# A change to a kernel

A Trainium2 kernel in raw Bass. Each change is traced through the code before it is run; then its result is given, and at the end why.

## The inputs

From the reference program:

~~~python
D_MODEL = 1024
BATCH = 1
SEQ = 1024
DEPTH = 1
CHUNK = 64
PLE_DIM = 256
EPS = 1e-6
A_HEADS = 8
A_HEAD_DIM = 64
A_WIDTH = A_HEADS * A_HEAD_DIM
A_LOOKBACK = 8
A_BAND = A_LOOKBACK + 1
REL_CLIP = 128
N_REL = 2 * REL_CLIP + 1
B_HEADS = 4
B_KEY_DIM = 128
B_VAL_DIM = 128
B_QK_WIDTH = B_HEADS * B_KEY_DIM
B_V_WIDTH = B_HEADS * B_VAL_DIM
CONV_WIDTH = 4
B_CONV_CH = 2 * B_QK_WIDTH + B_V_WIDTH
D_FF = ((8 * D_MODEL // 3 + 255) // 256) * 256
N_BRANCH = 2
SPLIT_A = 3 * A_WIDTH
SPLIT_CONV = SPLIT_A + B_CONV_CH
SPLIT_Z = SPLIT_CONV + B_V_WIDTH
SPLIT_BETA = SPLIT_Z + B_HEADS
SPLIT_DECAY = SPLIT_BETA + B_HEADS
D_IN = SPLIT_DECAY + N_BRANCH * D_MODEL
kernel_name = "hybrid_chunked_attn_gated_deltanet_block"
_drawn_inputs = setup_inputs
def setup_inputs(seed: int = 0) -> dict:
    key = jax.random.key(seed)
    ks = jax.random.split(key, 24)
    f32 = jnp.float32
    def nrm(k, shape, scale):
        return jax.random.normal(k, shape, f32) * scale
    def gain(k, shape):
        return 1.0 + 0.1 * jax.random.normal(k, shape, f32)
    x = jax.random.normal(ks[0], (BATCH, SEQ, D_MODEL), f32)
    p = jax.random.normal(ks[1], (DEPTH, BATCH, SEQ, PLE_DIM), f32)
    g_mix = gain(ks[2], (DEPTH, D_MODEL))
    w_in = nrm(ks[3], (DEPTH, D_MODEL, D_IN), D_MODEL ** -0.5)
    conv_w = nrm(ks[4], (DEPTH, CONV_WIDTH, B_CONV_CH), CONV_WIDTH ** -0.5)
    a_log = jnp.log(jax.random.uniform(ks[5], (DEPTH, B_HEADS), f32, 1.0, 16.0))
    dt = jnp.exp(jax.random.uniform(ks[6], (DEPTH, B_HEADS), f32,
                                    np.log(1e-3), np.log(1e-1)))
    dt_bias = dt + jnp.log(-jnp.expm1(-dt))
    rel_bias = nrm(ks[7], (DEPTH, A_HEADS, N_REL), 0.1)
    w_onorm = gain(ks[8], (DEPTH, B_VAL_DIM))
    w_branch_a = nrm(ks[9], (DEPTH, A_WIDTH, D_MODEL), A_WIDTH ** -0.5)
    w_branch_b = nrm(ks[10], (DEPTH, B_V_WIDTH, D_MODEL), B_V_WIDTH ** -0.5)
    w_out = nrm(ks[11], (DEPTH, D_MODEL, D_MODEL), D_MODEL ** -0.5)
    g_ffn = gain(ks[12], (DEPTH, D_MODEL))
    w_gate_up = nrm(ks[13], (DEPTH, D_MODEL, 2 * D_FF), D_MODEL ** -0.5)
    w_down = nrm(ks[14], (DEPTH, D_FF, D_MODEL), D_FF ** -0.5)
    g_ple = gain(ks[15], (DEPTH, D_MODEL))
    w_ple_gate = nrm(ks[16], (DEPTH, D_MODEL, D_MODEL), D_MODEL ** -0.5)
    w_ple_proj = nrm(ks[17], (DEPTH, PLE_DIM, D_MODEL), PLE_DIM ** -0.5)
    g_final = gain(ks[18], (D_MODEL,))
    return {"x": x, "p": p, "g_mix": g_mix, "w_in": w_in, "conv_w": conv_w,
            "a_log": a_log, "dt_bias": dt_bias, "rel_bias": rel_bias, "w_onorm": w_onorm,
            "w_branch_a": w_branch_a, "w_branch_b": w_branch_b, "w_out": w_out,
            "g_ffn": g_ffn, "w_gate_up": w_gate_up, "w_down": w_down,
            "g_ple": g_ple, "w_ple_gate": w_ple_gate, "w_ple_proj": w_ple_proj,
            "g_final": g_final}
def setup_inputs(seed=0):
    import zlib
    import numpy as np
    out = dict(_drawn_inputs(seed))
    spreads = {}
    factors = {'rel_bias': 8.0, 'g_ple': 3.601}
    for name, (base, spread) in spreads.items():
        noise = np.random.default_rng([zlib.crc32(name.encode()), seed]).standard_normal(out[name].shape)
        drawn = base * np.exp(spread * noise) if base else spread * noise
        out[name] = __import__('jax').numpy.asarray(drawn.astype(out[name].dtype))
    for name, factor in factors.items():
        out[name] = (out[name] * factor).astype(out[name].dtype)
    return out
~~~

## The kernel

This version passes the check below. Parts that the changes do not touch are left out, as marked.

~~~python
import numpy as np
import concourse.bass as bass
from concourse import mybir
from contextlib import ExitStack
S, D, P = 1024, 1024, 128
KT = D // P
HALF = 512
TOK_TILES = S // P
CHUNK = 64
A_HEADS, A_DIM, LOOKBACK, REL_CLIP = 8, 64, 8, 128
PAIRS = A_HEADS // 2
WINDOW = 5 * P
B_HEADS, B_DIM = 4, 128
CONV = 4
D_FF = 2816
GROUPS = D_FF // (2 * P)
# ... lines 17 to 22 left out
N_CONST = C_QKS + 12
P_GMIX, P_GFFN, P_GPLE, P_GFIN, P_CONV = 0, 8, 16, 24, 32
P_ONORM = P_CONV + 12 * CONV
P_ALOG, P_DTB = P_ONORM + 1, P_ONORM + 5
N_PARAM = P_ONORM + 9
# ... lines 28 to 36 stand in the diff
FILL_A = (4, 3, 3, 3, 3, 3, 3, 3, 2, 2, 2, 2, 2, 2, 2, 2, 2, 2, 3)
JOB_F = JOB_O + 8
JOB_T = JOB_F + 4 + 12 * (GROUPS - 1)
JOB_P = JOB_T + 8
def ffn_jobs(i):
    if isinstance(i, int) and i == 0:
# ... lines 43 to 48 stand in the diff
def hybrid_block(nc, x_t, p_t, blocks, consts_d, params_d, bias_d, out_t, spill):
    f32, f32r = mybir.dt.float32, mybir.dt.float32r
# ... lines 51 to 53 left out
    with ctx:
        BASE = 16512
        K = 1024
        def at(name, shape, dt, offset):
            return nc.alloc_sbuf_tensor_at(name, shape, dt, offset=BASE + offset)
        def sem(name):
            return ctx.enter_context(nc.semaphore(name))
# ... lines 61 to 66 left out
        dw_hi = [at(f"dw_hi{g}", [P, 2, S], f32r, 32 * K * g + 16 * K) for g in range(2)]
        dw_lo = [at(f"dw_lo{g}", [P, 2, S], f32r, 32 * K * g + 24 * K) for g in range(2)]
# ... lines 69 to 76 left out
        x_sb = at("x_sb", [P, 8, S], f32, 128 * K)
# ... lines 78 to 80 left out
        consts = at("consts", [P, N_CONST], f32, 184 * K)
        params = at("params", [P, N_PARAM], f32, 190 * K)
        rstd = at("rstd", [P, S], f32, 191 * K)
        tmp = [at(f"tmp{n}", [P, HALF], f32, 195 * K + 2 * K * n) for n in range(6)]
# ... lines 85 to 96 left out
        sumsq2 = at("sumsq2", [P, S], f32, 203 * K)
# ... lines 98 to 119 left out
        bd_rows = at("bd_rows", [8, S], f32, 195 * K)
# ... lines 121 to 146 left out
        acc = [ctx.enter_context(nc.psum_tensor(f"acc{n}", [P, HALF], f32)) for n in range(2)]
# ... lines 148 to 153 left out
            return t[:, c:c + HALF]
        def bank4(n):
# ... lines 156 to 161 stand in the diff
        acc_read = [sem(f"acc_read{s}") for s in range(2)]
        norm_hi, norm_lo, sq_made, sq_added, stat_ready, rstd_ready = sems(
            "norm_hi norm_lo sq_made sq_added stat_ready rstd_ready")
# ... lines 165 to 176 left out
        spilled = [sem(f"spilled{s}") for s in range(2)]
        gates_loaded = [sem(f"gates_loaded{s}") for s in range(2)]
# ... lines 179 to 182 left out
        o_sq, o_sum, o_ln, o_inv, o_normed, z_silu, yb_made, yb_h, yb_l = sems(
# ... lines 184 to 202 left out
        def num(n):
            return Num(None, 0, n)
        def tile_job(t, c):
            return num(JOB_A + 1 + c + 2 * t) if isinstance(t, int) else Num(t, 2, JOB_A + 1 + c)
        def lin(reg, step, base):
            return base if reg is None else reg * step + base
        def flat(t):
            return t[:, :, :].rearrange("p a b -> p (a b)")
# ... lines 211 to 217 stand in the diff
                act.wait_ge(acc_ready, free)
            nc.scalar.activation(dst, raw[n.parity][:, :], ACT.Copy).then_inc(hi_made, 1)
        def split_lo(pool, n, dst, hi):
            pool.wait_ge(hi_made, (n + 1).value)
            nc.gpsimd.tensor_tensor(dst, raw[n.parity][:, :], hi.bitcast(f32), ALU.subtract).then_inc(lo_made, 1)
        def fetch_hi(act, n, free):
            split_hi(act, n, flat(w_hi[n.parity]), free)
        def fetch_lo(pool, n):
            split_lo(pool, n, flat(w_lo[n.parity]), flat(w_hi[n.parity]))
# ... lines 227 to 229 left out
        def fetch_down_lo(pool, n, g):
            for r in range(2):
                split_lo(pool, n + r, dw_lo[g][:, r, :], dw_hi[g][:, r, :])
        def project(pe, job, w, src, ks, block_no=None, source_wait=None, between=None):
            for half in range(2):
                project_half(pe, job, w, src, ks, half, half, block_no if half == 0 else None,
                             source_wait if half == 0 else None)
                if half == 0 and between is not None:
                    between()
        def project_half(pe, job, w, src, ks, bank_no, half, block_no=None, source_wait=None):
            if block_no is not None:
                pe.wait_ge(lo_made, (block_no + 1).value)
            if not (isinstance(job, int) and job == 0):
                pe.wait_ge(acc_read[bank_no], job)
            for n, (kw, kx) in enumerate(ks):
                if source_wait is not None:
                    source_wait(n)
                for a, b in ((0, 0), (0, 1), (1, 0)):
                    last = nc.tensor.matmul(acc[bank_no][:, :], w[a](kw), src[b][:, kx, half_of(half)],
                                            start=(n == 0 and a == b), stop=(n == len(ks) - 1 and a == 1))
            last.then_inc(acc_ready, 1)
        def fill(pe, jobs, cut):
            for s in range(*cut):
                n, half, k = jobs[s // 16], s % 16 // 8, s % 8
                if s % 16 == 0:
                    pe.wait_ge(lo_made, (n + 1).value)
                if k == 0:
                    pe.wait_ge(acc_read[half], n.value)
                for a, b in ((w_hi, h_hi), (w_hi, h_lo), (w_lo, h_hi)):
                    last = nc.tensor.matmul(acc[half][:, :], a[n.parity][:, k, :], b[:, k, half_of(half)],
                                            start=(k == 0 and b is h_hi and a is w_hi), stop=(k == 7 and a is w_lo))
                if k == 7:
                    last.then_inc(acc_ready, 1)
        def spills(jobs):
            return jobs * 16 + 16
        def stage_out(dve, n, half):
            dve.wait_ge(spilled[n.parity], spills((n + -JOB_A).turn))
            job_done(dve, n.value, half)
            nc.vector.tensor_tensor(stage[n.parity][:, half_of(half)], acc[half][:, :], rstd[:, half_of(half)],
                                    ALU.mult).then_inc(acc_read[half], 1)
        def ring(n):
            return (lambda k: w_hi[n.parity][:, k, :]), (lambda k: w_lo[n.parity][:, k, :])
        def down_w(g, j):
            return (lambda r: dw_hi[g][:, r, j * P:(j + 1) * P]), (lambda r: dw_lo[g][:, r, j * P:(j + 1) * P])
        ALL = [(k, k) for k in range(8)]
        hx, h2x, mgx = (h_hi, h_lo), (h2_hi, h2_lo), (mg_hi, mg_lo)
        def job_done(eng, job, half):
            eng.wait_ge(acc_ready, job * 2 + (half + 1))
        def evacuated(eng, job, half):
            eng.wait_ge(acc_read[half], job + 1)
# ... lines 280 to 283 left out
        def stat_rstd(act, n, scratch):
            act.wait_ge(stat_ready, n)
            nc.scalar.activation(scratch[:, :], pair_a[:, :], ACT.Ln, bias=eps_col, scale=1.0 / D)
            act.drain()
            nc.scalar.activation(rstd[:, :], scratch[:, :], ACT.Exp, scale=-0.5).then_inc(rstd_ready, 1)
        def residual_hi(act, job, j, half, gcol, count):
            act.wait_ge(acc_read[half], job + 1)
            nc.scalar.activation(h2_hi[:, j, half_of(half)], x_sb[:, j, half_of(half)], ACT.Copy,
                                 scale=params[:, gcol + j:gcol + j + 1]).then_inc(norm_hi, 1)
# ... lines 293 to 301 stand in the diff
                                           params[:, gcol + j:gcol + j + 1],
                                           h2_hi[:, j, half_of(half)].bitcast(f32), ALU.mult, ALU.subtract
                                           ).then_inc(norm_lo, 1)
        def add_squares(pool, j, half, count):
# ... lines 306 to 315 stand in the diff
        HALF_STEP = [[e >= 8 * (h + 1) for s, e in fill_a].index(True) for h in range(6)]
        HALF_PLACE = [[e >= 8 * (h + 1) for s, e in fill_b].index(True) for h in range(4)]
# ... lines 318 to 327 stand in the diff
                sp.dma_start(raw[s][:, :], src).then_inc(raw_loaded[s], 16)
            def store(n):
                for half in range(2):
                    sp.wait_ge(acc_read[half], (n + 1).value)
                dst = spill[ds((n + -JOB_A).value, 1)].rearrange("a p n -> (a p) n")
                sp.dma_start(dst, stage[n.parity][:, :]).then_inc(spilled[n.parity], 16)
# ... lines 334 to 343 left out
            if N_BLK % 2:
                sp.wait_ge(lo_made, N_BLK - 2)
                sp.dma_start(raw[(N_BLK - 1) % 2][:, :], blocks[N_BLK - 1]).then_inc(raw_loaded[(N_BLK - 1) % 2], 16)
            for m in range(16):
                cols = half_of(m // 8)
                sp.wait_ge(out_made, m + 1)
                sp.dma_start(out_t[m % 8, :, cols], out_sb[:, m % 8, cols]).then_inc(out_stored, 16)
            sp.wait_ge(out_stored, 16 * 16)
        @block.gpsimd
        def _(pool):
# ... lines 354 to 404 left out
            def merge(i, ahead):
                for q in range(2):
                    fetch_lo(pool, Num(i, 2, BLK_M + q + 1))
                    if ahead:
                        pool.wait_ge(acc_read[1], i * 4 + (JOB_M + 2 * q + 2))
                        for c in range(2):
                            load(gate_sb[q][c], i * 4 + (20 + 2 * q + c), gates_loaded[q])
            with pool.Fori(0, 3) as i:
                merge(i, True)
            for q in range(2):
                fetch_lo(pool, num(BLK_M + 6 + q + 1))
            for j in range(8):
# ... lines 417 to 431 stand in the diff
                            g.tensor_tensor(tmp[half][:, :], tmp[half][:, :], rstd[:, half_of(half)],
                                            ALU.mult).then_inc(f_scaled, 1)
            group(0, None, 0, 0)
            with pool.Fori(0, 4) as i:
# ... lines 436 to 455 stand in the diff
                    g.tensor_copy(sumsq2[:, half], tmp[m % 2][:, :]).then_inc(sq_added, 1)
                else:
                    pool.wait_ge(sq_added, 32 + m)
                    g.tensor_tensor(sumsq2[:, half], sumsq2[:, half], tmp[m % 2][:, :], ALU.add).then_inc(sq_added, 1)
        @block.scalar
        def _(act):
# ... lines 462 to 479 stand in the diff
                idx = n.value
                act.wait_ge(l2_sum, idx + 1)
                A(lnb[:, :], (pair_a, pair_b)[n.parity][:, :], ACT.Ln, bias=eps_col).then_inc(l2_ln, 1)
                act.drain()
# ... lines 484 to 494 stand in the diff
                if sq_job:
                    act.drain()
                    A(sqv[(n + -5).parity][:, :], mixb[:, (n + -1).value, :], ACT.Square).then_inc(l2_sq, 1)
            fetch_hi(act, num(2), 2)
            for j in range(1, 6):
                conv_step(num(j), j > 4, False)
                if j == 2:
# ... lines 502 to 504 left out
                    act.drain()
# ... lines 506 to 509 left out
            act.drain()
            act.wait_ge(gc_ready, 1)
            A(gam[:, :], one[1][:, 0:32], ACT.Exp)
            A(neg_gc[:, :], one[1][:, 0:32], ACT.Copy, scale=-1.0).then_inc(gc_read, 1)
# ... lines 514 to 524 stand in the diff
                tok = ds(t * P, P)
                settle(act)
                A(kn[:, :, :], mixb[:, 4:8, tok], ACT.Copy).then_inc(tiles_in, 1)
# ... lines 528 to 566 left out
            act.drain()
            for c in (0, 2):
# ... lines 569 to 575 left out
                act.drain()
# ... lines 577 to 580 left out
                act.drain()
# ... lines 582 to 616 left out
            A(z_sb[3][:, :], z_sb[3][:, :], ACT.Silu).then_inc(z_silu, 1)
            act.wait_ge(oa_ready, 64)
# ... lines 619 to 627 stand in the diff
                    A(gate_sb[q][c][:, :], gate_sb[q][c][:, :], ACT.Sigmoid).then_inc(gate_sig, 1)
            def merge(i, q, ahead=True):
                n, j = Num(None if isinstance(i, int) else i, 2, BLK_M + q + (2 * i if isinstance(i, int) else 0)), i * 2 + q
                fetch_hi(act, n + 1, i * 8 + (2 * JOB_M + 4 * q))
                if ahead:
                    sigmoids(1 - q, i * 32 + (32 + 32 * q))
                for half in range(2):
                    act.wait_ge(merged_made, j * 2 + (half + 1))
# ... lines 636 to 641 stand in the diff
            merge(3, 0)
            merge(3, 1, False)
            act.wait_ge(acc_read[1], JOB_O)
            for k in range(4, 8):
                act.dma_start(x_sb[:, k, :], x_t[k]).then_inc(x_loaded[k], 16)
            for j in range(8):
                n = BLK_O + j
                fetch_hi(act, num(n + 1), 2 * (JOB_O + j))
                for half in range(2):
# ... lines 651 to 657 stand in the diff
                    before = ffn_jobs(i - 1)[0] if i else [0, 0, 0, JOB_O + 7]
                    down_free = 2 * (ffn_jobs(i - 1)[0][3] + 3) if i > 1 else 2 * JOB_F
                else:
                    jobs = [reg * (12 * step) + v for v in ffn_jobs(i)[0]]
                    before = [None, None, None, reg * (12 * step) + (ffn_jobs(i)[0][0] - 3)]
                    down_free = reg * (24 * step) + 2 * ffn_jobs(i)[0][0]
                for c in range(4):
                    free = before[3] if c == 0 else jobs[c - 1]
                    if c < 3:
                        if i or c:
# ... lines 668 to 675 stand in the diff
                            A(tmp[half][:, :], tmp[half][:, :], ACT.Silu).then_inc(f_silu, 1)
                        else:
                            evacuated(act, jobs[c], half)
                            A(hid_hi[gpar][:, c // 2, half_of(half)], tmp[2 + half][:, :], ACT.Copy
                              ).then_inc(f_hi, 1)
            group(0, None, 0, 0)
            with act.Fori(0, 4) as i:
# ... lines 683 to 701 stand in the diff
                A(sumsq2[:, half_of(half)], pair_a[:, half_of(half)], ACT.Ln, bias=eps_col, scale=1.0 / D)
                act.drain()
# ... lines 704 to 710 stand in the diff
                act.wait_ge(sq_added, 31 + m)
                A(tmp[m % 2][:, :], x_sb[:, m % 8, half_of(m // 8)], ACT.Square).then_inc(sq_made, 1)
                if m == 8:
                    final_rstd(0)
            final_rstd(1)
        @block.vector
# ... lines 717 to 728 stand in the diff
                if k == 0:
                    V.tensor_copy(sumsq[:, :], sq[0][:, :]).then_inc(sq0_added, 1)
                else:
                    TTs(sumsq[:, :], sumsq[:, :], sq[k % 2][:, :], ALU.add).then_inc(sq0_added, 1)
            def l2_scale(idx, job):
                dve.wait_ge(l2_inv, idx + 1)
                STT(mixb[:, job, :], mixb[:, job, :], consts[:, ds(C_QKS + job, 1)] if not isinstance(job, int)
                    else consts[:, C_QKS + job:C_QKS + job + 1], inv_l2[:, :], ALU.mult, ALU.mult).then_inc(l2_done, 1)
            def conv_step(n, scale_prev):
                j = n.value
                dve.drain()
                for half in range(2):
                    job_done(dve, j, half)
                    TTs(convin[:, 3 + half * HALF:3 + (half + 1) * HALF], acc[half][:, :], rstd[:, half_of(half)],
                        ALU.mult).then_inc(acc_read[half], 1)
                for w in range(CONV):
                    col = P_CONV + w - CONV + (j * CONV)
                    tap = params[:, col:col + 1] if isinstance(col, int) else params[:, ds(col, 1)]
                    dve.drain()
                    if w == 0:
                        if not (isinstance(j, int) and j < 3):
                            dve.wait_ge(silu_done, (n + -2).value)
                        last = TS(conv[n.parity][:, :], convin[:, 0:S], tap, None, ALU.mult)
                    else:
                        last = STT(conv[n.parity][:, :], convin[:, w:w + S], tap, conv[n.parity][:, :], ALU.mult, ALU.add)
# ... lines 754 to 764 stand in the diff
                    dve.drain()
                    dve.wait_ge(bd_ready, 1)
                    V.tensor_copy(gates8[:, :, :], one[0][:, 0:64].rearrange("p (t c) -> p t c", t=8))
                    dve.drain()
                    TTs(gates8[:, :, 4:8], gates8[:, :, 4:8],
                        params[:, P_DTB:P_DTB + 4].unsqueeze(1).to_broadcast([P, 8, 4]), ALU.add)
                    dve.drain()
# ... lines 772 to 775 left out
                    dve.drain()
                    TTs(gates8[:, :, 4:8], gates8[:, :, 4:8], b4, ALU.max).then_inc(bd_scaled, 1)
                if j == 3:
# ... lines 779 to 781 left out
                    dve.drain()
                    V.reciprocal(beta[:, :], beta[:, :])
                    dve.wait_ge(neg_a_made, 1)
                    STT(g4, g4, -1.0, neg_a[:, :].unsqueeze(1).to_broadcast([P, 8, 4]), ALU.mult, ALU.mult).then_inc(g_made, 1)
            for s in range(2):
                V.memset(stage[s][:, 0:1], 0.0).then_inc(spilled[s], 16)
# ... lines 788 to 790 left out
            dve.drain()
            TTs(gdiff[:, :], gdiff[:, :], one[1][:, 0:32], ALU.subtract).then_inc(gc_made, 1)
# ... lines 793 to 799 left out
            V.memset(state[:, :, :], 0.0).then_inc(state_made, 1)
# ... lines 801 to 803 left out
            def tile_log(t):
                TTs(gb[:, :, :], heads(ones), column(g_log, t), ALU.mult).then_inc(gb_made, 1)
# ... lines 806 to 872 left out
            with dve.Fori(0, 2) as i:
                for q in range(2):
                    p = i * 2 + q
                    dve.wait_ge(bias_loaded[q], i * 32 + 32)
                    for u in range(19):
                        b, base = u % 2, p * 16
                        if u < 16:
# ... lines 880 to 883 left out
                            STT(sc[b][:, :width], pair_a[:, :width], A_DIM ** -0.5,
                                biast[q][u % 2][:, WINDOW - width:], ALU.mult, ALU.add).then_inc(sc_read, 1)
                            dve.drain()
                            V.tensor_reduce(nmax[:, b:b + 1], sc[b][:, :width], AX.X, ALU.max, negate=True
                                            ).then_inc(max_made, 1)
                        if 2 <= u < 18:
# ... lines 890 to 893 left out
                            dve.drain()
                            if tt >= 2:
                                dve.wait_ge(yT_ready, p * 8 + (tt - 1))
                            TS(ytok[tt % 2][:, (v % 2) * 64:(v % 2) * 64 + 64], one[vb][:, 0:64], rsum[:, vb:vb + 1],
                               None, ALU.mult).then_inc(ya_norm, 1)
# ... lines 899 to 906 left out
            def gated(c):
                dve.wait_ge(z_silu, c + 1)
                TTs(mixb[:, 8 + c, :], mixb[:, 8 + c, :], z_sb[c][:, :], ALU.mult).then_inc(yb_made, 1)
            def gated_lo(c):
                dve.wait_ge(yb_h, c + 1)
                TTs(yb_lo[:, c, :], mixb[:, 8 + c, :], yb_hi[:, c, :].bitcast(f32), ALU.subtract).then_inc(yb_l, 1)
# ... lines 913 to 915 left out
            gated_lo(0)
            stage_out(dve, num(JOB_G + 15), 0)
# ... lines 918 to 924 stand in the diff
                for q in range(2):
                    j, job = i * 2 + q, i * 4 + (JOB_M + 2 * q)
                    dve.drain()
                    dve.wait_ge(gate_sig, i * 4 + (2 * q + 1))
                    for half in range(2):
                        job_done(dve, job, half)
                        TTs(prod[0][:, half_of(half)], acc[half][:, :], gate_sb[q][0][:, half_of(half)], ALU.mult
                            ).then_inc(acc_read[half], 1)
                    dve.wait_ge(gate_sig, i * 4 + (2 * q + 2))
                    for half in range(2):
                        cols = half_of(half)
                        job_done(dve, job + 1, half)
                        TTs(prod[1][:, cols], acc[half][:, :], gate_sb[q][1][:, cols], ALU.mult
                            ).then_inc(acc_read[half], 1)
                        dve.drain()
                        TTs(prod[0][:, cols], prod[0][:, cols], prod[1][:, cols], ALU.add).then_inc(merged_made, 1)
# ... lines 941 to 945 left out
            def residual(job, j, half):
                job_done(dve, job, half)
                TTs(x_sb[:, j, half_of(half)], x_sb[:, j, half_of(half)], acc[half][:, :], ALU.add
                    ).then_inc(acc_read[half], 1)
            for j in range(8):
                dve.wait_ge(x_loaded[j], 32)
                for half in range(2):
                    residual(JOB_O + j, j, half)
                dve.drain()
                for half in range(2):
                    residual_lo(dve, j, half, P_GFFN, 8)
            def group(i, reg, gpar, step):
                shift = 12 * step
                jobs = [lin(reg, shift, v) for v in ffn_jobs(i)[0]]
                downs = [lin(reg, shift, v) for v in ffn_jobs(i)[1]]
                for c in range(4):
                    tile_ = c // 2
                    dve.drain()
                    for half in range(2):
                        job_done(dve, jobs[c], half)
                        if c % 2 == 0:
                            TTs(tmp[half][:, :], acc[half][:, :], rstd[:, half_of(half)], ALU.mult
                                ).then_inc(acc_read[half], 1)
                        else:
                            dve.wait_ge(f_scaled, lin(reg, 4 * step, 4 * i + 2 * tile_ + half + 1))
                            TTs(tmp[2 + half][:, :], acc[half][:, :], tmp[half][:, :], ALU.mult
                                ).then_inc(acc_read[half], 1)
                    for half in range(2):
                        if c % 2:
                            dve.wait_ge(f_hi, lin(reg, 4 * step, 4 * i + 2 * tile_ + half + 1))
                            TTs(hid_lo[gpar][:, tile_, half_of(half)], tmp[2 + half][:, :],
                                hid_hi[gpar][:, tile_, half_of(half)].bitcast(f32), ALU.subtract).then_inc(f_lo, 1)
                        if downs:
                            residual(downs[2 * c], 2 * c, half)
                    if downs:
                        for half in range(2):
                            residual(downs[2 * c + 1], 2 * c + 1, half)
# ... lines 983 to 1001 left out
            def finish(j, half):
                STT(out_sb[:, j, half_of(half)], x_sb[:, j, half_of(half)], params[:, P_GFIN + j:P_GFIN + j + 1],
                    rstd[:, half_of(half)], ALU.mult, ALU.mult).then_inc(out_made, 1)
            dve.wait_ge(rstd_ready, 3)
            for m in range(16):
                j, half = m % 8, m // 8
                dve.drain()
                dve.wait_ge(acc_ready, 2 * (JOB_P + m) + 1)
                TTs(tmp[2 + m % 2][:, :], acc[0][:, :], rstd[:, half_of(half)], ALU.mult).then_inc(acc_read[0], 1)
                if m >= 10:
                    dve.wait_ge(rstd_ready, 4)
                    finish(m - 10, 0)
                dve.wait_ge(acc_ready, 2 * (JOB_P + m) + 2)
                dve.wait_ge(pg_sig, m + 1)
                TTs(tmp[2 + m % 2][:, :], acc[1][:, :], tmp[2 + m % 2][:, :], ALU.mult).then_inc(acc_read[1], 1)
                dve.drain()
# ... lines 1018 to 1021 left out
            dve.wait_ge(rstd_ready, 5)
# ... lines 1023 to 1025 left out
        def _(pe):
            mm, tr = nc.tensor.matmul, nc.tensor.transpose
            def l2_sums(n):
                idx = n.value
                pe.wait_ge(l2_sq, idx + 1)
                if not (isinstance(idx, int) and idx < 2):
                    pe.wait_ge(l2_ln, idx + -1)
                for half in range(2):
# ... lines 1034 to 1049 stand in the diff
                if j == 5:
                    pe.wait_ge(g_made, 1)
                    mm(one[1][:, 0:32], cum, g_log[:, :], start=True, stop=True)
                    mm(one[1][:, 32:64], chunk_ones, g_log[:, :], start=True, stop=True).then_inc(gc_ready, 1)
            for n in (num(7), num(8)):
                project(pe, n.value, ring(n), hx, ALL, n, None, lambda: l2_sums(n + -7))
            with pe.Fori(4, 6) as i:
                for c in range(2):
# ... lines 1058 to 1064 stand in the diff
            pe.wait_ge(l2_ln, 8)
            def tile_cumulate(t):
# ... lines 1067 to 1211 left out
            with pe.Fori(0, 4) as i:
                for q in range(2):
                    n, job = Num(i, 2, BLK_M + q), i * 4 + (JOB_M + 2 * q)
                    project(pe, job, ring(n), (ya_hi, ya_lo), [(k, k) for k in range(4)], n)
                    pe.wait_ge(yb_l, 4)
# ... lines 1217 to 1220 left out
            def final_sum(half):
                pe.wait_ge(sq_added, 40 + 8 * half)
                mm(pair_a[:, half_of(half)], ones, sumsq2[:, half_of(half)], start=True, stop=True
                   ).then_inc(stat_ready, 1)
            def sum_residual(count):
                pe.wait_ge(sq_added, count)
                stat_sum(pe, sumsq2)
            def group(i, reg, gpar, step):
                shift = 12 * step
                jobs = [lin(reg, shift, v) for v in ffn_jobs(i)[0]]
                downs = [lin(reg, shift, v) for v in ffn_jobs(i)[1]]
                n = Num(reg, 6 * step, BLK_F + 6 * i)
                for c in range(4):
                    wait = (lambda k: pe.wait_ge(norm_lo, 8 + 2 * k + 2)) if i == 0 and reg is None and c == 0 else None
                    project(pe, jobs[c], ring(n + c), h2x, ALL, n + c, wait,
                            None if wait is None else lambda: sum_residual(16))
                    if downs:
                        if c == 0:
                            pe.wait_ge(f_lo, lin(reg, 4 * step, 4 * i))
                        for j in (2 * c, 2 * c + 1):
                            project(pe, downs[j], down_w(1 - gpar, j), (hid_hi[1 - gpar], hid_lo[1 - gpar]),
                                    [(0, 0), (1, 1)])
# ... lines 1243 to 1247 left out
            group(10, None, 0, 0)
            pe.wait_ge(f_lo, 4 * GROUPS)
            pe.wait_ge(lo_made, BLK_F + 6 * GROUPS)
            for j in range(8):
                project(pe, JOB_T + j, down_w(0, j), (hid_hi[0], hid_lo[0]), [(0, 0), (1, 1)])
# ... lines 1253 to 1261 stand in the diff
                    final_sum(0)
            final_sum(1)
# ... lines 1264 to 1278 left out
def kernel(**inputs):
# ... lines 1280 to 1285 left out
    def col_blocks(w):
        k, n = w.shape[0] // P, w.shape[1] // P
        return w.reshape(k, P, n, P).transpose(2, 1, 0, 3).reshape(n, P, k * P)
# ... lines 1289 to 1294 left out
    ga, gb = col_blocks(w_in[:, o + 8:o + 8 + D]), col_blocks(w_in[:, o + 8 + D:o + 8 + 2 * D])
    wa, wb = col_blocks(a["w_branch_a"][0]), col_blocks(a["w_branch_b"][0])
    gate, up = col_blocks(a["w_gate_up"][0][:, :D_FF]), col_blocks(a["w_gate_up"][0][:, D_FF:])
    down = a["w_down"][0].reshape(D_FF // P, P, D)
    parts = [col_blocks(wbd), vb, kb, qb, np.stack([qa, ka, va], 1), z,
# ... lines 1300 to 1306 stand in the diff
    for c, g in ((P_GMIX, a["g_mix"][0]), (P_GFFN, a["g_ffn"][0]), (P_GPLE, a["g_ple"][0]), (P_GFIN, a["g_final"])):
        params[:, c:c + 8] = g.reshape(8, P).T
    cw = a["conv_w"][0].reshape(CONV, 3, B_HEADS, P)[:, ::-1]
    params[:, P_CONV:P_CONV + 12 * CONV] = cw.reshape(CONV, 12, P).transpose(2, 1, 0).reshape(P, 48)
    params[:, P_ONORM] = a["w_onorm"][0]
# ... lines 1312 to 1317 left out
    x_t = np.ascontiguousarray(a["x"][0].T).reshape(8, P, S)
# ... lines 1319 to 1327 left out
~~~

## The check

Each version is built for the chip and then run in the instruction-level simulator with its race detector on. The run must end, and the outputs must be finite and agree with the reference within bounds. A version can fail by a data race, a semaphore race, a deadlock, NaN or inf, wrong values, a read of memory that it has not written, or a refusal by the build. The simulator fills memory that was never written with NaN and refuses most reads of bytes that still belong to an earlier tile.

## Change 1, to the kernel above

~~~diff
--- before.py
+++ after.py
@@ -28,9 +28,8 @@
 BLK_A, BLK_G, BLK_M = 13, 29, 45
 BLK_O = BLK_M + 8
 BLK_F = BLK_O + 8
-BLK_PP = BLK_F + 6 * GROUPS
-BLK_PG = BLK_PP + 2
-N_BLK = BLK_PG + 16
+BLK_P = BLK_F + 6 * GROUPS
+N_BLK = BLK_P + 2 + 16
 JOB_A, JOB_G, JOB_M = BLK_A, BLK_G, BLK_M
 JOB_O = JOB_M + 2 * 8
 FILL_B = (1, 4, 2) + (2, 2) * 5 + (1, 1, 2, 1)
@@ -43,6 +42,8 @@
         return [JOB_F + c for c in range(4)], []
     base = JOB_F + 4 + (i - 1) * 12
     return [base + 3 * c for c in range(4)], [base + 3 * (n // 2) + 1 + n % 2 for n in range(8)]
+def ple_block(m):
+    return BLK_P + m + (2 if m else 0)
 def cuts(counts):
     ends = [sum(counts[:n + 1]) for n in range(len(counts))]
     return list(zip([0] + ends, ends))
@@ -156,6 +157,8 @@
             return bank(n).rearrange("p (h i) -> p h i", h=4)
         def sems(names):
             return [sem(n) for n in names.split()]
+        bd_rows_made = sem("bd_rows_made")
+        params_loaded = sem("params_loaded")
         smalls_loaded, hi_made, lo_made, acc_ready = sems("smalls_loaded hi_made lo_made acc_ready")
         x_loaded = [sem(f"x_loaded{k}") for k in range(8)]
         raw_loaded = [sem(f"raw_loaded{s}") for s in range(2)]
@@ -211,7 +214,7 @@
         def half_of(h):
             return slice(h * HALF, (h + 1) * HALF)
         def settle(eng):
-            eng.wait_ge(smalls_loaded, 32)
+            eng.wait_ge(smalls_loaded, 16)
         def split_hi(act, n, dst, free):
             act.wait_ge(raw_loaded[n.parity], (n.turn + 1) * 16)
             if free is not None:
@@ -293,9 +296,9 @@
             squares(act, j, half, count)
         def squares(act, j, half, count):
             c = count + 2 * j + half
-            if c >= 2:
-                act.wait_ge(sq_added, c - 1)
-            nc.scalar.activation(tmp[half][:, :], x_sb[:, j, half_of(half)], ACT.Square).then_inc(sq_made, 1)
+            if c >= 4:
+                act.wait_ge(sq_added, c - 3)
+            nc.scalar.activation(tmp[c % 4][:, :], x_sb[:, j, half_of(half)], ACT.Square).then_inc(sq_made, 1)
         def residual_lo(dve, j, half, gcol, count):
             dve.wait_ge(norm_hi, count + 2 * j + half + 1)
             nc.vector.scalar_tensor_tensor(h2_lo[:, j, half_of(half)], x_sb[:, j, half_of(half)],
@@ -306,10 +309,10 @@
             c = count + 2 * j + half
             pool.wait_ge(sq_made, c + 1)
             if j == 0:
-                nc.gpsimd.tensor_copy(sumsq2[:, half_of(half)], tmp[half][:, :]).then_inc(sq_added, 1)
+                nc.gpsimd.tensor_copy(sumsq2[:, half_of(half)], tmp[c % 4][:, :]).then_inc(sq_added, 1)
             else:
                 pool.wait_ge(sq_added, c - 1)
-                nc.gpsimd.tensor_tensor(sumsq2[:, half_of(half)], sumsq2[:, half_of(half)], tmp[half][:, :],
+                nc.gpsimd.tensor_tensor(sumsq2[:, half_of(half)], sumsq2[:, half_of(half)], tmp[c % 4][:, :],
                                         ALU.add).then_inc(sq_added, 1)
         fill_b, fill_a = cuts(FILL_B), cuts(FILL_A)
         FETCH_STEP = [max(0, [e > 16 * c for s, e in fill_a].index(True)) for c in range(3)]
@@ -318,10 +321,10 @@
         block = ctx.enter_context(nc.Block())
         @block.sync
         def _(sp):
-            sp.dma_start(consts[:, :], consts_d).then_inc(smalls_loaded, 16)
-            sp.dma_start(params[:, :], params_d).then_inc(smalls_loaded, 16)
+            sp.dma_start(params[:, :], params_d).then_inc(params_loaded, 16)
             for s in range(2):
                 sp.dma_start(raw[s][:, :], blocks[s]).then_inc(raw_loaded[s], 16)
+            sp.dma_start(consts[:, :], consts_d).then_inc(smalls_loaded, 16)
             def load(i, s):
                 sp.wait_ge(lo_made, i * 2 + (s - 1))
                 src = blocks[ds(i * 2 + s, 1)].rearrange("a p n -> (a p) n")
@@ -417,15 +420,14 @@
                 fetch_lo(pool, num(BLK_O + j + 1))
                 for half in range(2):
                     add_squares(pool, j, half, 0)
-            def group(i, reg, gpar, step, last=False):
+            def group(i, reg, gpar, step):
                 n = Num(reg, 6 * step, BLK_F + 6 * i)
                 for c in range(4):
                     if c < 3:
                         fetch_lo(pool, n + (c + 1))
                     else:
                         fetch_down_lo(pool, n + 4, gpar)
-                        if not last:
-                            fetch_lo(pool, n + 6)
+                        fetch_lo(pool, n + 6)
                     if c % 2 == 0:
                         for half in range(2):
                             pool.wait_ge(f_silu, lin(reg, 4 * step, 4 * i + c + half + 1))
@@ -436,20 +438,17 @@
                 group(1, i, 1, 2)
                 group(2, i, 0, 2)
             group(9, None, 1, 0)
-            group(10, None, 0, 0, last=True)
+            group(10, None, 0, 0)
             pool.wait_ge(acc_ready, 2 * JOB_T)
             pool.dma_start(p_raw[:, :, :], p_t.rearrange("k p n -> p k n")).then_inc(p_loaded, 16)
             for j in range(8):
                 for half in range(2):
                     add_squares(pool, j, half, 16)
-                if j < 2:
-                    split_lo(pool, num(BLK_PP + j), dw_lo[1][:, j, :], dw_hi[1][:, j, :])
-                if j == 2:
-                    fetch_lo(pool, num(BLK_PG))
-            fetch_lo(pool, num(BLK_PG + 1))
+            fetch_down_lo(pool, num(BLK_P + 1), 1)
+            fetch_lo(pool, num(ple_block(1)))
             for m in range(16):
                 if 0 < m < 15:
-                    fetch_lo(pool, num(BLK_PG + m + 1))
+                    fetch_lo(pool, num(ple_block(m + 1)))
                 pool.wait_ge(sq_made, 33 + m)
                 half = half_of(m // 8)
                 if m % 8 == 0:
@@ -462,18 +461,18 @@
             A = nc.scalar.activation
             for k in range(8):
                 act.dma_start(x_sb[:, k, :], x_t[k]).then_inc(x_loaded[k], 16)
-            act.wait_ge(smalls_loaded, 32)
+            act.wait_ge(params_loaded, 16)
             for k in range(8):
                 act.wait_ge(x_loaded[k], 16)
                 A(h_hi[:, k, :], x_sb[:, k, :], ACT.Copy, scale=params[:, P_GMIX + k:P_GMIX + k + 1]
                   ).then_inc(norm_hi, 1)
+                if k < 2:
+                    fetch_hi(act, num(k), None)
+            for k in range(8):
                 if k >= 2:
                     act.wait_ge(sq0_added, k - 1)
                 A(sq[k % 2][:, :], x_sb[:, k, :], ACT.Square).then_inc(sq0_made, 1)
-                if k == 0:
-                    fetch_hi(act, num(0), None)
-                if k == 1:
-                    fetch_hi(act, num(1), None)
+            act.wait_ge(smalls_loaded, 16)
             stat_rstd(act, 1, lnb)
             A(neg_a[:, :], params[:, P_ALOG:P_ALOG + 4], ACT.Exp).then_inc(neg_a_made, 1)
             def l2_inverse(n):
@@ -484,11 +483,14 @@
                 if not (isinstance(idx, int) and idx == 0):
                     act.wait_ge(l2_done, idx)
                 A(inv_l2[:, :], lnb[:, :], ACT.Exp, scale=-0.5).then_inc(l2_inv, 1)
-            def conv_step(n, sq_job, inverse_prev):
+            def conv_step(n, sq_job, inverse_prev, l2_first=None):
                 j = n.value
                 fetch_hi(act, n + 2, j * 2 + 2)
                 if inverse_prev:
                     l2_inverse(n + -7)
+                if l2_first is not None:
+                    act.drain()
+                    l2_inverse(num(l2_first))
                 act.wait_ge(conv_done, j)
                 settle(act)
                 A(mixb[:, (n + -1).value, :], conv[n.parity][:, :], ACT.Silu).then_inc(silu_done, 1)
@@ -514,11 +516,11 @@
             act.wait_ge(gc_made, 1)
             A(kds[:, :], gdiff[:, :], ACT.Exp).then_inc(gc_read, 1)
             A(sqv[1][:, :], mixb[:, 5, :], ACT.Square).then_inc(l2_sq, 1)
-            with act.Fori(3, 6) as i:
+            with act.Fori(3, 5) as i:
                 conv_step(Num(i, 2, 1), True, True)
                 conv_step(Num(i, 2, 2), True, True)
-            act.drain()
-            l2_inverse(num(6))
+            conv_step(num(11), True, True)
+            conv_step(num(12), True, True, l2_first=6)
             act.drain()
             l2_inverse(num(7))
             def tile_in(t):
@@ -619,9 +621,6 @@
             for c in range(4):
                 act.wait_ge(yb_made, c + 1)
                 A(yb_hi[:, c, :], mixb[:, 8 + c, :], ACT.Copy).then_inc(yb_h, 1)
-            act.wait_ge(yb_l, 4)
-            for k in range(4):
-                act.dma_start(x_sb[:, k, :], x_t[k]).then_inc(x_loaded[k], 16)
             def sigmoids(q, count):
                 act.wait_ge(gates_loaded[q], count)
                 for c in range(2):
@@ -636,6 +635,9 @@
                     settle(act)
                     A(mg_hi[:, j, half_of(half)], prod[0][:, half_of(half)], ACT.Copy).then_inc(mg_h, 1)
             sigmoids(0, 32)
+            act.wait_ge(yb_l, 4)
+            for k in range(4):
+                act.dma_start(x_sb[:, k, :], x_t[k]).then_inc(x_loaded[k], 16)
             with act.Fori(0, 3) as i:
                 merge(i, 0)
                 merge(i, 1)
@@ -651,7 +653,7 @@
                     residual_hi(act, JOB_O + j, j, half, P_GFFN, 0)
             fetch_hi(act, num(BLK_F + 1), 2 * JOB_F)
             stat_rstd(act, 2, sumsq2)
-            def group(i, reg, gpar, step, last=False):
+            def group(i, reg, gpar, step):
                 n = Num(reg, 6 * step, BLK_F + 6 * i)
                 if reg is None:
                     jobs = ffn_jobs(i)[0]
@@ -668,8 +670,7 @@
                             fetch_hi(act, n + (c + 1), (free + 1) * 2)
                     else:
                         fetch_down_hi(act, n + 4, gpar, down_free)
-                        if not last:
-                            fetch_hi(act, n + 6, (free + 1) * 2)
+                        fetch_hi(act, n + 6, (free + 1) * 2)
                     for half in range(2):
                         if c % 2 == 0:
                             evacuated(act, jobs[c], half)
@@ -683,19 +684,17 @@
                 group(1, i, 1, 2)
                 group(2, i, 0, 2)
             group(9, None, 1, 0)
-            group(10, None, 0, 0, last=True)
+            group(10, None, 0, 0)
             for j in range(8):
                 for half in range(2):
                     residual_hi(act, JOB_T + j, j, half, P_GPLE, 16)
-                if j < 2:
-                    split_hi(act, num(BLK_PP + j), dw_hi[1][:, j, :], 2 * JOB_T)
-                if j == 2:
-                    fetch_hi(act, num(BLK_PG), 2 * JOB_T)
-                if j == 3:
+                if j in (4, 5):
+                    split_hi(act, num(BLK_P + j - 3), dw_hi[1][:, j - 4, :], 2 * JOB_T)
+                if j == 6:
                     act.wait_ge(p_loaded, 16)
                     for k in range(2):
                         A(hid_hi[1][:, k, :], p_raw[:, k, :], ACT.Copy).then_inc(p_hi, 1)
-            fetch_hi(act, num(BLK_PG + 1), 2 * JOB_T)
+            fetch_hi(act, num(ple_block(1)), 2 * JOB_T)
             stat_rstd(act, 3, sumsq2)
             def final_rstd(half):
                 act.wait_ge(stat_ready, 4 + half)
@@ -704,7 +703,7 @@
                 A(rstd[:, half_of(half)], sumsq2[:, half_of(half)], ACT.Exp, scale=-0.5).then_inc(rstd_ready, 1)
             for m in range(16):
                 if 0 < m < 15:
-                    fetch_hi(act, num(BLK_PG + m + 1), 2 * (JOB_P + m))
+                    fetch_hi(act, num(ple_block(m + 1)), 2 * (JOB_P + m))
                 act.wait_ge(acc_read[0], JOB_P + m + 1)
                 A(tmp[2 + m % 2][:, :], tmp[2 + m % 2][:, :], ACT.Sigmoid).then_inc(pg_sig, 1)
                 act.wait_ge(x4_made, m + 1)
@@ -717,12 +716,14 @@
         def _(dve):
             V = nc.vector
             TTs, STT, TS = V.tensor_tensor, V.scalar_tensor_tensor, V.tensor_scalar
-            dve.wait_ge(smalls_loaded, 32)
+            dve.wait_ge(params_loaded, 16)
             V.memset(convin[:, 0:4], 0.0)
             for k in range(8):
                 dve.wait_ge(norm_hi, k + 1)
                 STT(h_lo[:, k, :], x_sb[:, k, :], params[:, P_GMIX + k:P_GMIX + k + 1],
                     h_hi[:, k, :].bitcast(f32), ALU.mult, ALU.subtract).then_inc(norm_lo, 1)
+            dve.wait_ge(smalls_loaded, 16)
+            for k in range(8):
                 if k:
                     dve.wait_ge(sq0_added, k)
                 dve.wait_ge(sq0_made, k + 1)
@@ -754,11 +755,12 @@
                 last.then_inc(conv_done, 1)
                 if scale_prev:
                     l2_scale((n + -7).value, (n + -3).value)
-            dve.wait_ge(rstd_ready, 1)
             for half in range(2):
                 job_done(dve, 0, half)
-                TTs(bd_rows[:, half_of(half)], acc[half][0:8, :], rstd[0:8, half_of(half)], ALU.mult
-                    ).then_inc(acc_read[half], 1)
+                V.tensor_copy(bd_rows[:, half_of(half)], acc[half][0:8, :]).then_inc(acc_read[half], 1)
+            dve.drain()
+            dve.wait_ge(rstd_ready, 1)
+            TTs(bd_rows[:, :], bd_rows[:, :], rstd[0:8, :], ALU.mult).then_inc(bd_rows_made, 1)
             for j in range(1, 7):
                 conv_step(num(j), False)
                 if j == 1:
@@ -918,7 +920,8 @@
             gated(3)
             for c in range(1, 4):
                 gated_lo(c)
-            stage_out(dve, num(JOB_G + 15), 1)
+                if c == 1:
+                    stage_out(dve, num(JOB_G + 15), 1)
             for s in range(2):
                 dve.wait_ge(spilled[s], spills(16))
             with dve.Fori(0, 4) as i:
@@ -1034,16 +1037,15 @@
                     last = mm((pair_a, pair_b)[n.parity][:, half_of(half)], ones, sqv[n.parity][:, half_of(half)],
                               start=True, stop=True)
                 last.then_inc(l2_sum, 1)
-            pe.wait_ge(smalls_loaded, 32)
             def sum_x():
+                pe.wait_ge(smalls_loaded, 16)
                 pe.wait_ge(sq0_added, 8)
                 stat_sum(pe, sumsq)
-            project(pe, 0, ring(num(0)), hx, ALL, num(0), lambda n: pe.wait_ge(norm_lo, n + 1), sum_x)
+            project(pe, 0, ring(num(0)), hx, ALL, num(0), lambda n: pe.wait_ge(norm_lo, n + 1))
             for j in range(1, 7):
-                project(pe, j, ring(num(j)), hx, ALL, num(j))
-                if j == 1:
-                    for half in range(2):
-                        pe.wait_ge(acc_read[half], 1)
+                project(pe, j, ring(num(j)), hx, ALL, num(j), None, sum_x if j == 1 else None)
+                if j == 2:
+                    pe.wait_ge(bd_rows_made, 1)
                     for t in range(TOK_TILES):
                         last = tr(one[0][:, t * 8:(t + 1) * 8], bd_rows[:, t * P:(t + 1) * P], ident[0:8, 0:8])
                     last.then_inc(bd_ready, 1)
@@ -1058,7 +1060,9 @@
                     n = Num(i, 2, 1 + c)
                     project(pe, n.value, ring(n), hx, ALL, n, None, lambda: l2_sums(n + -7))
             n = num(BLK_A)
-            project(pe, JOB_A, ring(n), hx, ALL, n, None, lambda: l2_sums(num(6)))
+            fill(pe, [n], (0, 3))
+            l2_sums(num(6))
+            fill(pe, [n], (3, 16))
             l2_sums(num(7))
             pe.wait_ge(gc_made, 1)
             pe.wait_ge(gc_read, 2)
@@ -1253,9 +1257,10 @@
             for m in range(16):
                 half = m // 8
                 wait = (lambda k: pe.wait_ge(norm_lo, 24 + 2 * k + 2)) if m == 0 else None
-                project_half(pe, JOB_P + m, ring(num(BLK_PG + m)), h2x, ALL, 0, half, num(BLK_PG + m), wait)
+                project_half(pe, JOB_P + m, ring(num(ple_block(m))), h2x, ALL, 0, half, num(ple_block(m)), wait)
                 if m == 0:
                     sum_residual(32)
+                    pe.wait_ge(lo_made, BLK_P + 3)
                     pe.wait_ge(p_lo, 2)
                 project_half(pe, JOB_P + m, down_w(1, m % 8), (hid_hi[1], hid_lo[1]), [(0, 0), (1, 1)], 1, half)
                 if m == 8:
@@ -1300,7 +1305,8 @@
              np.stack([ga, gb], 1), np.concatenate([wa, wb], 2), col_blocks(a["w_out"][0])]
     for g in range(GROUPS):
         parts += [gate[2 * g], up[2 * g], gate[2 * g + 1], up[2 * g + 1], down[2 * g], down[2 * g + 1]]
-    parts += [a["w_ple_proj"][0].reshape(2, P, D)] + [col_blocks(a["w_ple_gate"][0])] * 2
+    ple = col_blocks(a["w_ple_gate"][0])
+    parts += [ple[:1], a["w_ple_proj"][0].reshape(2, P, D), ple[1:], ple]
     blocks = np.concatenate([x.reshape(-1, P, D) for x in parts]).astype(f, copy=False)
     assert blocks.shape[0] == N_BLK
     params = np.zeros((P, N_PARAM), f)
~~~

### Trace

1. The hunks in diff order.
- `BLK_P` replaces `BLK_PP`/`BLK_PG`; new `ple_block`.
- New semaphores `bd_rows_made`, `params_loaded`; `settle` waits for 16.
- `squares`/`add_squares` rotate `tmp[c % 4]`.
- SP loads `params` first, `consts` after the first raws.
- Pool and ACT: group 10 fetches block n+6; the proj split moves later.
- ACT start: all norms, then all squares.
- ACT `conv_step` gains `l2_first`; the loop shrinks to Fori(3, 5).
- ACT reload of `x_sb[0..3]` moves behind `sigmoids(0, 32)`.
- DVE start: `h_lo` loop, then the sums; `bd_rows` copied raw, then scaled.
- DVE `stage_out(JOB_G+15, 1)` moves earlier.
- PE: `sum_x` in job 1, transposes after job 2, job 13 by `fill`, new PLE order and wait.
- Host: `parts` order.

2. Block numbering. `parts` ends with ple[0] at BLK_P, proj at +1 and +2, ple[1..7] at +3..+9, ple[0..7] at +10..+17. `ple_block(0)`=BLK_P, (1)=+3, (7)=+9, (8)=+10, (15)=+17. Each m lands on column m % 8, and N_BLK is BLK_P+18, the old total. Parities alternate from m=0 (+0) to m=1 (+3) to m=2 (+4). Indices agree.

3. Does any ring fetch overwrite weights still in use? In group 10, n+6 has the slot of n+2, whose job is `jobs[2]`; `(free + 1) * 2` with `free = jobs[2]` waits for exactly that job. BLK_P+3 has the slot of n+3, finished below `2 * JOB_T`. In the loop, m=1 fetches +4 into the slot of +0 after acc_ready 2*(JOB_P+1), so job JOB_P is done. `dw_hi[1]` was read last by group 10's downs, also below `2 * JOB_T`.

4. Order of hi and lo. ACT makes +0 (group 10), +1, +2 (j=4, 5), +3; Pool the same. Can raw loading lock? +2 needs lo of +0, made in group 10; +3 needs lo of +1, made once Pool finishes `add_squares`. ACT asks for +3 after all its squares, and Pool needs only those. PE's `pe.wait_ge(lo_made, BLK_P + 3)` covers both proj halves before `down_w(1, ...)`; `block_no` covers +0. No cycle among printed lines. The DVE lines that make `p_lo` (983 to 1001) are left out; ACT now makes `p_hi` after j=6 instead of j=3. Whether DVE asks for it inside its residual loop cannot be seen.

5. `tmp[c % 4]`: c=4 waits sq_added 1, so the add of c=0 has read tmp[0]; c=15 waits 12, covering c=11. For count 16, c=16 waits 13 and c=12 is covered. Does c=18 overwrite `tmp[2]` while DVE reads it for `hid_lo`? ACT's `residual_hi` waits `acc_read[half]` JOB_T+1, and PE starts JOB_T after f_lo 4*GROUPS. Closed. At the end, the final loop's m=0 waits 31 and m=1 waits 32, while the last readers of tmp[0] and tmp[1] are adds 29 and 30. DVE overwrites tmp[2] only after `rstd_ready` 3, which follows `sum_residual(32)`. In the first round tmp[2] and tmp[3] span 199K to 203K, clear of `sumsq2` at 203K. Merge-phase users there must be finished, because job JOB_O needs every merged tile.

6. Semaphore split. `params_loaded` reaches 16 from one DMA, `smalls_loaded` 16 from the other; the Trainium skill's DMA page says the full 16 means all data landed, so both waits are sound. ACT and DVE wait for params before the first scale. ACT waits for consts before `eps_col`; PE waits inside `sum_x` before `ones`, and `ident` comes later. Every printed wait for 32 was changed.

7. Startup chain. DVE's `h_lo` needs norm_hi only. PE job 0 needs norm_lo and lo_made 1. DVE copies `acc[half][0:8, :]` after acc_ready 1 and 2, raising acc_read to 1. Job 1 half 0 passes, `sum_x` waits sq0_added 8 (DVE sums precede the copy), stat_ready comes, ACT makes rstd, and DVE scales `bd_rows` after a drain and raises `bd_rows_made`. PSUM to SBUF copy on VectorE and both inputs at partition 0 are legal.

8. Does moving the transposes behind job 2 lock against `dve.wait_ge(bd_ready, 1)` after conv_step(1)? Job 2 needs acc_read 2, given inside conv_step(1), and block 2, fetched by ACT after acc_ready 2. Both precede DVE's wait. PE then sees bd_rows_made, already raised. No lock.

9. Does the early copy hit live bytes? `bd_rows` covers 195K to 199K, and is now written before rstd is ready, while `sumsq` and `lnb` live. Their addresses are left out (lines 85 to 96 and 98 to 119). `rstd` at 191K..195K is disjoint. Later conv buffers coexisted before. This place stays open only for unseen lines.

10. `l2_first`. Fori(3, 5) covers 7..10, then 11, 12. In step 12 ACT fetches 14 (acc_ready 26, job 12 done), runs inverse 5 (l2_sum 6, l2_done 5 from conv_step(11)), then inverse 6: l2_sum 7 and l2_done 6. PE reaches `l2_sums(num(6))` after three fill slots, which need acc_read[0] 13 (conv_step(12)'s evacuation) and lo_made 14 (block 13, fetched in step 11). l2_sq 7 was made in step 11; l2_ln 5 holds. DVE's scale 5 needs l2_inv 6, just given, and its taps need silu_done 10. So l2_done 6 arrives. Square 7 overwrites `sqv[1]` after l2_sum 6. The drain separates the `lnb` reuse. No cycle.

11. `fill(pe, [n], (0, 3))` then (3, 16): start at k=0, acc_ready at k=7 of each half, as `project`; half 1 waits acc_read[1] 13 at slot 8. The open group is in acc[0], `l2_sums` writes `pair_a`, a different bank, so no `has_written` bit is cleared under it (PSUM page of the Trainium skill).

12. `stage_out(..., 1)` between `gated_lo(1)` and (2) depends on PE's gate job, which precedes the PE's yb_l wait. The x reload still follows `yb_l` 4, and `x_loaded` 32 guards JOB_O. Nothing in `sigmoids` waits on x.

13. Weighing: every printed wait closes. The riskiest new access is the raw write of `bd_rows` before rstd; its consumer is closed by `pe.wait_ge(bd_rows_made, 1)`, its overlay by lines not printed. The `p_hi` delay is the second reservation. The forecast is a pass.

Verdict before the run: it passes the check (chance of passing: 77 in 100).

### Result

The version passed the check.

## Why change 1 passed

A near version failed with a data race:

~~~text
RaceCondition: Single-core race (core 0)
READ(dw_lo1_60) without proper synchronization with prior op WRITE(dw_lo1_60) which is Pool instruction #291, but this READ is only synchronized with Pool instructions through #290.
Prior Instruction I-771 :  PL TensorTensor wait:S[hi_made]>=129 out=[dt.float32r@dw_lo1_60_set:[[2048, 128], [1, 1024]]] in=[dt.float32@raw0_70_set:[[1024, 128], [1, 1024]], dt.float32@dw_hi1_58_set:[[2048, 128], [1, 1024]]] op=AluOpType.subtract  update:S[lo_made]++1
[cut]
~~~

From that version to this one:

~~~diff
--- before.py
+++ after.py
@@ -1261,4 +1261,5 @@
                 if m == 0:
                     sum_residual(32)
+                    pe.wait_ge(lo_made, BLK_P + 3)
                     pe.wait_ge(p_lo, 2)
                 project_half(pe, JOB_P + m, down_w(1, m % 8), (hid_hi[1], hid_lo[1]), [(0, 0), (1, 1)], 1, half)
~~~

The weakest place is the first projection half in the PLE loop. The old block order put the two `w_ple_proj` blocks before the first gate block, so `project_half`'s `block_no` wait, `lo_made` at BLK_PG + 1 = BLK_PP + 3, covered both. Now `ple_block(0)` is BLK_P = 127 and the projection is 128 and 129. The same wait asks only for 128, which is the low half of block 127.

The near version differs by one line, `pe.wait_ge(lo_made, BLK_P + 3)`. Its message names Pool #291, waiting for `hi_made` >= 129 and reading raw0: block 128, written to the first 1024 columns of `dw_lo1`. Sync through #290 fits the last `add_squares`, which `sum_residual(32)` waits for (likely). The reader is likely PE's `down_w(1, m % 8)` matmul; the message does not name it. `p_lo`, still awaited there, does not order Pool's later write.

With the line, 130 increments of the in-order count put both `dw_lo[1]` slices, and the `hi_made` waits before them, ahead of PE. The deciding rule, that a read on another engine must be ordered after the write's completion (here by a wait reaching the writer's own increment), comes from the message and the code; the Trainium skill's overview likewise says engines synchronize only through semaphores.

On a chip. No chip run of this version is shown, and a pass in the simulator leaves that open.

The trace in hindsight. The forecast was right. Step 4 decided it: it quoted `pe.wait_ge(lo_made, BLK_P + 3)` as covering both projection halves, though it did not say that the block reorder had removed the older cover through `block_no`. Step 13 named the raw write of `bd_rows` as the riskiest access; the near run instead points to the access in step 4. The pass settles, for the simulator, the open doubts of step 9 (overlay addresses left out) and step 4 (when DVE asks for `p_hi`). Step 5's merge-phase claim and step 12's gate-job order also rested on left-out lines.

To carry over. When blocks in a counted fetch sequence are reordered, recompute for each consumer which block its existing count now reaches; a wait that covered an earlier block may no longer cover it once that block moves later.
